# A change to a kernel

A Trainium2 kernel in Tile. Each change is traced through the code before it is run; then its result is given, and at the end why.

## The inputs

From the reference program:

~~~python
D_MODEL = 1024
BATCH = 1
SEQ = 512
DEPTH = 2
WINDOWS = (128, 512, 2048)
DILATIONS = (1, 4, 16)
N_GROUPS = 3
HEADS_PER_GROUP = 8
HEAD_DIM = 128
N_ATTN_HEADS = N_GROUPS * HEADS_PER_GROUP
ATTN_OUT_WIDTH = HEADS_PER_GROUP * HEAD_DIM
QKV_WIDTH = N_GROUPS * 3 * HEADS_PER_GROUP * HEAD_DIM
NUM_BUCKETS = 32
MAX_DISTANCE = 2048
LRU_WIDTH = D_MODEL
LRU_BLOCKS = 4
LRU_BLOCK_WIDTH = LRU_WIDTH // LRU_BLOCKS
LRU_CONV_WIDTH = 4
LRU_C = 8.0
D_FF = 3 * D_MODEL
FFN_CONV_WIDTH = 3
RMS_EPS = 1e-6
NEG_INF = -1e30
N_ATTN_LAYERS = (DEPTH + 1) // 2
N_LRU_LAYERS = DEPTH // 2
kernel_name = "hybrid_dilated_attn_rglru_convffn"
_drawn_inputs = setup_inputs
def setup_inputs(seed: int = 0) -> dict:
    key = jax.random.key(seed)
    ks = jax.random.split(key, 32)
    f32 = jnp.float32
    nrm = lambda k, shape, s: jax.random.normal(k, shape, f32) * s
    gain = lambda k: 1.0 + 0.05 * jax.random.normal(k, (DEPTH, D_MODEL), f32)
    a_target = jax.random.uniform(ks[20], (N_LRU_LAYERS, LRU_WIDTH), f32, 0.9, 0.999)
    p = a_target ** (1.0 / LRU_C)
    lam = jnp.log(p) - jnp.log1p(-p)
    return {
        "x": nrm(ks[0], (BATCH, SEQ, D_MODEL), 1.0),
        "norm_mix_pre": gain(ks[1]),
        "norm_mix_post": gain(ks[2]),
        "norm_ffn_pre": gain(ks[3]),
        "norm_ffn_post": gain(ks[4]),
        "rel_bias": nrm(ks[5], (NUM_BUCKETS, N_ATTN_HEADS), 0.5),
        "attn_w_qkv": nrm(ks[6], (N_ATTN_LAYERS, D_MODEL, QKV_WIDTH), D_MODEL ** -0.5),
        "attn_w_o": nrm(ks[7], (N_ATTN_LAYERS, ATTN_OUT_WIDTH, D_MODEL), ATTN_OUT_WIDTH ** -0.5),
        "lru_w_in": nrm(ks[8], (N_LRU_LAYERS, D_MODEL, 2 * LRU_WIDTH), D_MODEL ** -0.5),
        "lru_conv_w": nrm(ks[9], (N_LRU_LAYERS, LRU_CONV_WIDTH, LRU_WIDTH), LRU_CONV_WIDTH ** -0.5),
        "lru_conv_b": nrm(ks[10], (N_LRU_LAYERS, LRU_WIDTH), 0.02),
        "lru_ga_w": nrm(ks[11], (N_LRU_LAYERS, LRU_BLOCKS, LRU_BLOCK_WIDTH, LRU_BLOCK_WIDTH), LRU_BLOCK_WIDTH ** -0.5),
        "lru_ga_b": nrm(ks[12], (N_LRU_LAYERS, LRU_BLOCKS, LRU_BLOCK_WIDTH), 0.02),
        "lru_gx_w": nrm(ks[13], (N_LRU_LAYERS, LRU_BLOCKS, LRU_BLOCK_WIDTH, LRU_BLOCK_WIDTH), LRU_BLOCK_WIDTH ** -0.5),
        "lru_gx_b": nrm(ks[14], (N_LRU_LAYERS, LRU_BLOCKS, LRU_BLOCK_WIDTH), 0.02),
        "lru_lambda": lam,
        "lru_w_out": nrm(ks[15], (N_LRU_LAYERS, LRU_WIDTH, D_MODEL), LRU_WIDTH ** -0.5),
        "ffn_w_up": nrm(ks[16], (DEPTH, D_MODEL, 2 * D_FF), D_MODEL ** -0.5),
        "ffn_conv_w": nrm(ks[17], (DEPTH, FFN_CONV_WIDTH, 2 * D_FF), FFN_CONV_WIDTH ** -0.5),
        "ffn_conv_b": nrm(ks[18], (DEPTH, 2 * D_FF), 0.02),
        "ffn_w_down": nrm(ks[19], (DEPTH, D_FF, D_MODEL), D_FF ** -0.5),
    }
def setup_inputs(seed=0):
    import zlib
    import numpy as np
    out = dict(_drawn_inputs(seed))
    spreads = {}
    factors = {'lru_ga_b': 28.589, 'lru_gx_b': 8.0}
    for name, (base, spread) in spreads.items():
        noise = np.random.default_rng([zlib.crc32(name.encode()), seed]).standard_normal(out[name].shape)
        drawn = base * np.exp(spread * noise) if base else spread * noise
        out[name] = __import__('jax').numpy.asarray(drawn.astype(out[name].dtype))
    for name, factor in factors.items():
        out[name] = (out[name] * factor).astype(out[name].dtype)
    return out
~~~

## The kernel

This version passes the check below. Parts that the changes do not touch are left out, as marked.

~~~python
import math
from contextlib import ExitStack
import numpy as np
import concourse.bass as bass
import concourse.tile as tile
from concourse import mybir
from concourse.masks import make_identity
from concourse._compat import with_exitstack
F32 = mybir.dt.float32
F32R = mybir.dt.float32r
I32 = mybir.dt.int32
AF = mybir.ActivationFunctionType
ALU = mybir.AluOpType
AX = mybir.AxisListType
P = 128
S = 512
D = 1024
KD = D // P
HEADS = 8
HD = 128
D_FF = 3 * D
EPS = 1e-6
NEG = -1e30
BUCKETS = 32
MAX_DISTANCE = 2048
SCALE = HD**-0.5
TOE = 384
W_UNITS = 8
RAW_BUFS = 2
SLOTS = {"gate": 1, "pair": 2}
ADDED = ("first", "mix", "sum", "first1", "sum1")
GEN_BUFS = 29
TOE_BUFS = 2
CP_PAD = 8
WARM = 14
PAIRS = [([0, 1], False), ([2, 3], True), ([4, 5], True), ([6, 7], True), ([8, 9], True), ([10, 11], False)]
WIDE_STEPS = (1, 2, 2, 2)
TOKEN_PACE = (1, 1, 1, 1, 1, 1, 1, 1)
SHORT_ORDER = [
    ([0, 1], [0, 1, 2]), ([0], [3]), ([2, 3], [0]), ([1], [3]), ([2, 3], [1]), ([2], [2, 3]), ([3], [2, 3]),
]
LAST_ORDER = [
    ([0, 1], [0, 1, 2]), ([2], [0]), ([0], [3]), ([1], [3]), ([3], [0]), ([2, 3], [1]), ([2], [2, 3]), ([3], [2, 3]),
]
VALUE_STEPS = [("l", 1, 1), ("l", 2, 0), ("l", 2, 1), ("l", 3, 0), ("l", 3, 1), ("s", 0, 0)]
VALUE_STEPS += [("s", 0, 2), ("s", 0, 3), ("s", 1, 0), ("s", 1, 1), ("s", 1, 2), ("s", 1, 3)]
def _bucket(dist):
    max_exact = BUCKETS // 2
    d = np.maximum(dist, 1).astype(np.float64)
    large = max_exact + (
        np.log(d / max_exact) / np.log(MAX_DISTANCE / max_exact) * (BUCKETS - max_exact)
    ).astype(np.int32)
    large = np.minimum(large, BUCKETS - 1)
    return np.where(dist < max_exact, dist, large).astype(np.int32)
def _layout_constants():
    onehot = np.zeros((BUCKETS + 1, 3, TOE), np.float32)
    j = np.arange(TOE)
    n0, n1 = 255 - j, 127 - j
    rows = [
        np.where((n0 >= 0) & (n0 <= 128), _bucket(np.clip(n0, 0, 128)), BUCKETS),
        np.where((n1 >= 0) & (n1 <= 127), _bucket(np.clip(n1, 0, 127) * 4), BUCKETS),
        np.where((n1 >= 0) & (n1 <= 127) & (n1 % 4 == 0), _bucket(np.clip(n1, 0, 127) // 4 * 16), BUCKETS),
    ]
    for g in range(3):
        onehot[rows[g], g, j] = 1.0
    p = np.arange(P)
    e = np.zeros((P, 4, P), np.float32)
    for a in range(4):
        e[p, a, 32 * a + p // 4] = 1.0
    back = (p[:, None] % 32 == p[None, :] // 4).astype(np.float32)
    block = (p[:, None] // 32 == np.arange(4)[None, :]).astype(np.float32)
    res = (p[:, None] % 4 == np.arange(4)[None, :]).astype(np.float32)
    return {"c_onehot": onehot, "c_e": e, "c_back": back, "c_res": np.concatenate([res, block], 1)}
@with_exitstack
def kernel_body(
    ctx: ExitStack,
    tc: tile.TileContext,
    x: bass.AP,
    norm_mix_pre: bass.AP,
    norm_mix_post: bass.AP,
    norm_ffn_pre: bass.AP,
    norm_ffn_post: bass.AP,
    rel_bias: bass.AP,
    attn_w_qkv: bass.AP,
    attn_w_o: bass.AP,
    lru_w_in: bass.AP,
    lru_conv_w: bass.AP,
    lru_conv_b: bass.AP,
    lru_ga_w: bass.AP,
    lru_ga_b: bass.AP,
    lru_gx_w: bass.AP,
    lru_gx_b: bass.AP,
    lru_lambda: bass.AP,
    lru_w_out: bass.AP,
    ffn_w_up: bass.AP,
    ffn_conv_w: bass.AP,
    ffn_conv_b: bass.AP,
    ffn_w_down: bass.AP,
    c_onehot: bass.AP,
    c_e: bass.AP,
    c_back: bass.AP,
    c_res: bass.AP,
    out: bass.AP,
):
    nc = tc.nc
    ctx.enter_context(tc.manual_schedule())
    cp = ctx.enter_context(tc.tile_pool(name="cp", bufs=1))
    twice = cp.tile([P, CP_PAD], F32, tag="pad", name="pad")
    htp = ctx.enter_context(tc.tile_pool(name="htp", bufs=1))
    wp = ctx.enter_context(tc.tile_pool(name="wp", bufs=W_UNITS))
    gp = ctx.enter_context(tc.tile_pool(name="gp", bufs=GEN_BUFS))
    sp = ctx.enter_context(tc.tile_pool(name="sp", bufs=8))
    pp = ctx.enter_context(tc.tile_pool(name="pp", bufs=8, space=bass.MemoryType.PSUM))
    dp = ctx.enter_context(tc.tile_pool(name="dp", bufs=1, space=bass.MemoryType.DRAM))
    uid = [0]
    def nm(s):
        uid[0] += 1
        return f"{s}{uid[0]}"
    def gen(dt=F32, s="g"):
        return gp.tile([P, 512], dt, tag="g", name=nm(s))
    def psum(s="ps"):
        return pp.tile([P, 512], F32, tag="ps", name=nm(s))
    def small(cols, s="s"):
        return sp.tile([P, cols], F32, tag=f"s{cols}", name=nm(s))
    mm = nc.tensor.matmul
    ident = cp.tile([P, P], F32, tag="ident", name="ident")
    make_identity(nc, ident)
    xs_sb = []
    def load_x(t, cuts=1, src=None):
        xt = htp.tile([P, D], F32, tag="x", name=nm("x"), bufs=8)
        n = D // cuts
        for i in range(cuts):
            c = slice(i * n, (i + 1) * n)
            nc.sync.dma_start(xt[:, c], (x[0, t * P : (t + 1) * P, :] if src is None else src)[:, c])
        return xt
    def gains(*srcs, eng=nc.gpsimd):
        g = cp.tile([P, 2, D], F32, tag="gain", name=nm("gain"))
        for i, (src, layer) in enumerate(srcs):
            row = src[layer]
            eng.dma_start(g[:, i, :], bass.AP(tensor=row.tensor, offset=row.offset, ap=[[0, P], [1, D]]))
        return [g[:, i, :] for i in range(2)]
    def split(hi, lo, raw):
        nc.scalar.activation(hi, raw, AF.Copy)
        nc.vector.tensor_tensor(lo, raw, hi.bitcast(F32), op=ALU.subtract)
    plan = []
    state = {"dma": 0, "cv": 0, "live": 0, "next": 0, "read": 0, "rows": False, "hold": False, "slots": 4}
    raws, units, pieces = {}, {}, []
    sides, first_tiles = [], []
    total = {"open": True, "sum": None}
    finished, after = set(), {}
    def parts_of(kind, raw):
        if kind == "feat":
            return [raw[:, :, m * P : (m + 1) * P] for m in range(2)]
        if kind in ("first", "first1"):
            return []
        if kind == "left":
            total["left"] = raw
            return [raw[:, 0:4, :]]
        if kind == "mix":
            low_parts()
            nc.vector.tensor_tensor(raw, raw, total["left"][:, 0:4, :], op=ALU.add)
            return [raw, total["left"][:, 4:8, :]]
        if kind == "value" or kind == "sum" and raw.shape[2] == 512:
            return [raw[:, 2 * i : 2 * i + 2, :] for i in range(2)]
        if kind in SLOTS:
            return raw
        if kind == "rows":
            return [raw[:, i : i + 1, :] for i in range(2)]
        return [raw]
    def pump(limit=2, now=False):
        for _ in range(limit):
            while not pieces and state["cv"] < state["dma"]:
                i = state["cv"]
                pieces.extend((i, j, u) for j, u in enumerate(parts_of(plan[i][0], raws.pop(i))))
                state["cv"] += 1
            if pieces and state["live"] < W_UNITS:
                i, j, raw = pieces.pop(0)
                last = not pieces
                hi, lo = (
                    wp.tile([P] + list(raw.shape[1:]), F32R, tag=t, name=nm("w" + t)) for t in ("hi", "lo")
                )
                if i < 2 or now:
                    low_parts()
                    h = raw.shape[1] // 2
                    cuts = [(slice(None), slice(0, h)), (slice(None), slice(h, 2 * h))]
                    if raw.shape[1] == 1:
                        cuts = [(slice(None), slice(0, 1), slice(n, n + 512)) for n in (0, 512)]
                    for c in cuts:
                        split(hi[c], lo[c], raw[c])
                    finished.add((i, j))
                    if last:
                        done_reading(i)
                else:
                    nc.scalar.activation(hi, raw, AF.Copy)
                    low_parts()
                    late.append((i, j, lo, raw, hi, last))
                units[i, j] = (hi, lo)
                state["live"] += 1
            loads()
    late = []
    def low_parts():
        for i, j, lo, raw, hi, last in late:
            finished.add((i, j))
            nc.vector.tensor_tensor(lo, raw, hi.bitcast(F32), op=ALU.subtract)
            if last:
                done_reading(i)
        late.clear()
    def done_reading(i):
        kind = plan[i][0]
        if kind in SLOTS:
            state["slots"] += SLOTS[kind]
        elif kind not in ("left", "sum", "sum1"):
            state["read"] += 1
    def loads():
        while state["dma"] < len(plan):
            kind = plan[state["dma"]][0]
            if kind in ADDED:
                full = after.get(state["dma"], None) not in finished or not total["open"]
            elif kind in SLOTS:
                full = state["slots"] < SLOTS[kind]
            else:
                full = state["dma"] - state["read"] >= RAW_BUFS
            if full:
                break
            load()
    def sum_tile(cols):
        if total["sum"] is None:
            total["sum"] = cp.tile([P, 512 // cols, 4, cols], F32, tag="gain", name=nm("sum"))
        return total["sum"]
# ... lines 230 to 242 left out
    def load():
# ... lines 244 to 247 left out
        if kind in SLOTS:
            n = SLOTS[kind]
            raw = [htp.tile([P, kd // n, cols], F32, tag="x", name=nm("raw"), bufs=8) for _ in range(n)]
            state["read"] += 1
            state["slots"] -= n
        else:
            raw = wp.tile([P, kd, cols], F32, tag="raw", name=nm("raw"), bufs=RAW_BUFS)
# ... lines 255 to 269 left out
    def chunk():
        i = state["next"]
        state["next"] += 1
        return i
    def take(i, j):
        while (i, j) not in units:
            before = state["live"]
            pump(1, True)
            if before == state["live"]:
                low_parts()
                loads()
                pump(1, True)
            assert before != state["live"], (i, j, plan[i][0], state, total["open"])
        if any((i, j) == key[:2] for key in late):
            low_parts()
        return units[i, j]
    def done(n=1):
        state["live"] -= n
    def side(steps, delay=1, late=False):
        sides.append([delay, steps, late])
    def tick():
        run_sides(False)
        if not state["hold"]:
            pump(1 if state["live"] >= W_UNITS - 2 else 2)
        if state["rows"]:
            low_parts()
            loads()
        run_sides(True)
    def run_sides(late):
        for s in list(sides):
            if s[2] != late:
                continue
            s[0] -= 1
            if s[0] <= 0:
                try:
                    s[0] = next(s[1])
                except StopIteration:
                    sides.remove(s)
    def drain():
        while sides:
            tick()
    def w_part(w, r0, c0, kind, behind=None):
        plan.append((kind, 4, 256, [(w[r0 : r0 + 512, c0 : c0 + 256].rearrange("(k p) c -> p k c", p=P), 256)]))
        after[len(plan) - 1] = behind
    def w_cols(w, c0, kind="feat"):
        plan.append((kind, KD, 256, [(w[:, c0 : c0 + 256].rearrange("(k p) c -> p k c", p=P), KD)]))
    def w_value(w, *cuts):
        for i in range(2):
            rows = w[i * 512 : (i + 1) * 512, :]
            plan.append(
                ("value", 4, 512, [(rows[:, c0 : c0 + n].rearrange("(k p) c -> p k c", p=P), n) for c0, n in cuts])
            )
    def w_quarter(kind, w, i, cuts):
        rows = w[i * 512 : (i + 1) * 512, :]
        plan.append(
            (kind, 4, 512, [(rows[:, c0 : c0 + n].rearrange("(k p) c -> p k c", p=P), n) for c0, n in cuts])
        )
    def w_rows(w, r0, kind="rows"):
        plan.append((kind, 2, D, [(w[r0 : r0 + 256, :].rearrange("(k p) c -> p k c", p=P), 2)]))
    PASSES = [(0, 0), (0, 1), (1, 0)]
    def mm3(dst, l, r, start, stop):
        for n, (a, b) in enumerate(PASSES):
            mm(dst, l[a], r[b], start=start and n == 0, stop=stop and n == 2)
    def rms(parts, before=None, after=None):
# ... lines 334 to 349 left out
    def root_table():
        one = small(1)
        nc.scalar.activation(one, ident[:, 0:1], AF.Sqrt)
    def halves(ap):
        return [ap[:, 0:512], ap[:, 512:1024]]
    def new_hT():
        return tuple(htp.tile([P, KD, S], F32R, tag=f"hT{i}", name=nm(f"hT{i}")) for i in range(2))
    def prenorm(t, hT, g, wait):
        xh, gh = halves(xs_sb[t]), halves(g)
        xs = [gen(s="xs") for _ in range(2)]
        def gained(i):
            nc.vector.tensor_tensor(xs[i], xh[i], gh[i], op=ALU.mult)
        y, q = rms(xh, lambda: gained(0), lambda: gained(1))
        for i in range(2):
            nc.vector.tensor_scalar(xs[i], xs[i], y, q, op0=ALU.mult, op1=ALU.mult)
        yield wait
        transposed(t, xs, hT)
    def transposed(t, xs, hT, parts=(0, 1)):
        for i in parts:
            ps = psum("tr")
            for k in range(4):
                nc.tensor.transpose(ps[:, k * P : (k + 1) * P], xs[i][:, k * P : (k + 1) * P], ident)
            ps3 = ps.rearrange("p (k c) -> p k c", k=4)
            hi = hT[0][:, 4 * i : 4 * i + 4, t * P : (t + 1) * P]
            lo = hT[1][:, 4 * i : 4 * i + 4, t * P : (t + 1) * P]
            nc.scalar.activation(hi, ps3, AF.Copy)
            nc.vector.tensor_tensor(lo, ps3, hi.bitcast(F32), op=ALU.subtract)
# ... lines 377 to 408 left out
    def postnorm(t, banks, g, final):
        xh, gh = halves(xs_sb[t]), halves(g)
        u = [gen(s="post") for _ in range(2)]
        def gained(i):
            nc.vector.tensor_tensor(u[i], banks[i], gh[i], op=ALU.mult)
        y, q = rms(banks, lambda: gained(0), lambda: gained(1))
        nc.vector.tensor_tensor(y, y, q, op=ALU.mult)
        for i in range(2):
            nc.vector.scalar_tensor_tensor(xh[i], u[i], y, xh[i], op0=ALU.mult, op1=ALU.add)
            if final:
                nc.sync.dma_start(out[0, t * P : (t + 1) * P, i * 512 : (i + 1) * 512], xh[i])
    def norms(t, banks, post_g, pre_g, hT, spill):
        state["hold"] = t >= 2
        postnorm(t, banks, post_g, hT is None)
        if spill:
            nc.sync.dma_start(spill[t], xs_sb[t])
        if hT is not None:
            yield from prenorm(t, hT, pre_g, 3 if t == 3 else 4)
        if t == 3:
            state["hold"] = False
            total["open"] = True
    def feat(W, hT, dst, n0, n1):
        for k in range(KD):
            mm3(
                dst[:, n0:n1],
                [w[:, k, :] for w in W],
                [h[:, k, n0:n1] for h in hT],
                k == 0,
                k == KD - 1,
            )
    def corner(hT, i, j):
        return lambda a: hT[a][:, 4 * i : 4 * i + 4, j * 256 : (j + 1) * 256]
    def token_sums(hT):
# ... lines 442 to 448 left out
        def make(pace):
            pace = iter(pace)
            prior, rest = None, []
            for name in (3, 2, 4, 1):
                hi, lo = (htp.tile([P, 4, 256], F32R, tag="x", name=nm("T"), bufs=8) for _ in range(2))
# ... lines 454 to 477 left out
    def feat_tiles(n, hT, sink, halves=False, between=None):
        if halves:
            ids = [chunk() for _ in range(n)]
            W = {}
# ... lines 482 to 502 left out
    def rows_proj(nchunks, act, order, post, pre, spill=None):
        A = {}
        seq = []
        for _, cs in order:
            seq += [k for c in cs for k in (2 * c, 2 * c + 1) if k not in seq]
        def prep(n):
            for k in seq[:n]:
                a = None if k in A else act(k)
                if a:
                    A[k] = a
        def run():
            return rows_run(nchunks, A, prep, seq, order, post, pre, spill)
        return prep, run
    def rows_run(nchunks, A, prep, seq, order, post, pre, spill):
        total.update(open=False, sum=None)
        post_g, pre_g = gains(*[g for g in (post, pre) if g is not None])
        hT = new_hT() if pre is not None else None
        W, banks = {}, {}
        left = {}
        uses = {k: 8 for k in range(2 * nchunks)}
        root_table()
        state["rows"] = True
        for tiles, chunks in order:
            for c in chunks:
                if c not in W:
                    i = chunk()
                    W[c] = (i, 0), (i, 1)
                last = len(tiles) == 1
                if last:
                    prep(seq.index(2 * c) + 4)
                    loop = [[(tiles[0], i, kk) for i in range(2) for kk in range(2)]]
                else:
                    loop = [[(t, i, kk) for t in tiles for i in range(2)] for kk in range(2)]
                for n, part in enumerate(loop):
                    prep(seq.index(2 * c + n) + 3)
                    for t, i, kk in part:
                        k = 2 * c + kk
                        if t not in banks:
                            banks[t] = [psum("acc"), psum("acc")]
                            left[t] = [2 * nchunks, 2 * nchunks]
                        mm3(
                            banks[t][i],
                            [a[:, t * P : (t + 1) * P] for a in A[k]],
                            [v[:, 0, i * 512 : (i + 1) * 512] for v in take(*W[c][kk])],
                            left[t][i] == 2 * nchunks,
                            left[t][i] == 1,
                        )
                        left[t][i] -= 1
                        uses[k] -= 1
                        if not uses[k]:
                            done()
                    for t in tiles:
                        if left[t] == [0, 0]:
                            side(norms(t, banks[t], post_g, pre_g, hT, spill))
                    tick()
        state["rows"] = False
        return hT
    def act_split(srcs):
        def f(k):
            if isinstance(srcs, dict) and k not in srcs:
                return None
            hi, lo = gen(F32R, "ahi"), gen(F32R, "alo")
            split(hi, lo, srcs[k])
            return hi, lo
        return f
    def columns(parts):
        n = sum(c for _, c in parts)
        st = gen(s="st")
        at = 0
        for src, c in parts:
            nc.sync.dma_start(st[at : at + c, :P], src)
            at += c
        ps = psum("cols")
        nc.tensor.transpose(ps[:, :n], st[:n, :P], ident[:n, :n])
        res = cp.tile([P, n], F32, tag=f"cols{n}", name=nm("cols"), bufs=4 if n == 96 else 1)
        nc.vector.tensor_copy(res, ps[:, :n])
        return res
    ffn_cols, lru_cols = {}, []
    def feature_columns():
        v = lambda r: r.rearrange("(j p) -> j p", p=P)
        v2 = lambda r: r.rearrange("n (j p) -> (n j) p", p=P)
        cl = columns(
            [(v(lru_conv_w[0, k]), 8) for k in range(4)]
            + [(v(lru_conv_b[0]), 8), (v2(lru_ga_b[0]), 8), (v2(lru_gx_b[0]), 8), (v(lru_lambda[0]), 8)]
        )
        lam = cl[:, 56:64]
        la, z, sv, s2, qv = (small(8) for _ in range(5))
        c8 = cp.tile([P, 8], F32, tag="c8", name="c8")
        nc.vector.scalar_tensor_tensor(z, lam, -1.0, lam, op0=ALU.mult, op1=ALU.min)
        nc.scalar.activation(z, z, AF.Exp)
        nc.vector.tensor_scalar(sv, z, 2.0, None, op0=ALU.add)
        nc.vector.reciprocal(sv, sv)
        nc.vector.tensor_tensor(sv, sv, z, op=ALU.mult)
        nc.vector.tensor_tensor(s2, sv, sv, op=ALU.mult)
        nc.vector.tensor_scalar(qv, s2, 1.0 / 17.0, None, op0=ALU.mult)
        for n in (15, 13, 11, 9, 7, 5, 3):
            nc.vector.scalar_tensor_tensor(qv, qv, 1.0 / n, s2, op0=ALU.add, op1=ALU.mult)
        nc.vector.scalar_tensor_tensor(qv, qv, 1.0, sv, op0=ALU.add, op1=ALU.mult)
        nc.vector.tensor_scalar(la, lam, 0.0, 8.0, op0=ALU.min, op1=ALU.mult)
        nc.vector.scalar_tensor_tensor(c8, qv, -16.0, la, op0=ALU.mult, op1=ALU.add)
        nc.vector.tensor_scalar(cl[:, 56:64], c8, -1.0, None, op0=ALU.mult)
        nc.vector.tensor_scalar(twice, c8, 2.0, None, op0=ALU.mult)
        lru_cols.extend([cl, c8])
        yield 1
        for layer in range(2):
            cw, cb = ffn_conv_w[layer], ffn_conv_b[layer]
            ca = columns([(v(cw[0]), 48), (v(cw[1]), 48)])
            cc = columns([(v(cw[2]), 48), (v(cb), 48)])
            ffn_cols[layer] = (ca, cc)
            yield 1
    def ffn(layer, hT, post, pre, spill):
        ca, cc = ffn_cols[layer]
        def conv(ps, j):
            u = gen(s="u")
            nc.scalar.activation(
                u, ps, AF.Identity, scale=cc[:, j : j + 1], bias=cc[:, 48 + j : 49 + j]
            )
            for d, wc in ((1, ca[:, 48 + j : 49 + j]), (2, ca[:, j : j + 1])):
                nc.vector.scalar_tensor_tensor(
                    u[:, d:], ps[:, : S - d], wc, u[:, d:], op0=ALU.mult, op1=ALU.add
                )
            return u
        gv = {}
        def gated(b, ps, k):
            u = conv(ps, k if b < 2 else 24 + k)
            if b < 2:
                nc.scalar.activation(u, u, AF.Gelu_apprx_tanh)
            if k in gv:
                nc.vector.tensor_tensor(gv[k], gv[k], u, op=ALU.mult)
            else:
                gv[k] = u
        total_of, make = token_sums(hT)
        def sevenths(j):
            outs = {}
            def product(piece, act, *then):
                W = take(*piece)
                q = psum("vq")
                for n in range(2):
                    for k in range(4):
                        mm3(
                            q[:, n * 256 : (n + 1) * 256],
                            [w[:, k, n * P : (n + 1) * P] for w in W],
                            [act(a)[:, k, :] for a in range(2)],
                            k == 0,
                            k == 3,
                        )
                done()
                return q
            def out(p, s, a, q, op):
                if p not in outs:
                    outs[p] = [gen(s="w") for _ in range(2)]
                for n in range(2):
                    c = slice(n * 256, (n + 1) * 256)
                    nc.vector.tensor_tensor(outs[p][n][:, s * 256 : (s + 1) * 256], a[:, c], q[:, c], op=op)
            tt, add, sub = nc.vector.tensor_tensor, ALU.add, ALU.subtract
            c, y = gen(s="c"), gen(s="y")
            left = chunk()
            q = product((left, 0), corner(hT, 0, 0))
            nc.scalar.activation(c, q, AF.Copy)
            yield
            chunk()
            mix = chunk()
            q = product((mix, 0), total_of(3))
            tt(y, c, q, op=add)
            yield
            q = product((mix, 1), corner(hT, 1, 0))
            out(0, 0, c, q, add)
            yield
            q = product((chunk(), 0), total_of(2))
            tt(y, q, y, op=sub)
            tt(c, q, c, op=sub)
            yield
            chunk()
            q = product((chunk(), 0), total_of(4))
            out(1, 0, y, q, sub)
            yield
            q = product((chunk(), 0), corner(hT, 1, 1))
            tt(c, q, c, op=sub)
            yield
            q = product((chunk(), 0), total_of(1))
            out(1, 1, y, q, add)
            out(0, 1, c, q, sub)
            def ends():
                for p in range(2):
                    for n in range(2):
                        gated(0, outs[p][n], 2 * (j + p) + n)
                        yield 2
            side(ends())
        order = [([0, 1, 2, 3], range(9)), ([0], range(9, 12)), ([1], range(9, 12))]
        order += [([2, 3], [9]), ([2], [10, 11]), ([3], [10, 11])]
        prep, run = rows_proj(12, act_split(gv), order, post, pre)
        for js, wide in PAIRS:
            steps = sevenths(js[0]) if wide else None
            at = iter(WIDE_STEPS if wide else (0,) * 16)
            def between():
                for _ in range(next(at)):
                    next(steps, None)
                    tick()
            for j in js:
                if j == 11:
                    prep(3)
                if j == 1:
                    side(make(TOKEN_PACE))
                def sink(b, ps):
                    gated(2 if wide else b, ps, 2 * j + b % 2)
                feat_tiles(1 if wide else 2, hT, sink, j == 0, between)
        for t in range(4):
            xs_sb[t] = load_x(t, src=spill[t])
        return run()
    def attention(hT, post, pre, spill):
        e_sb = gen(s="e")
        back = cp.tile([P, P], F32, tag="back", name="back")
        res2 = cp.tile([P, 8], F32, tag="res", name="res")
        res, block = res2[:, 0:4], res2[:, 4:8]
        rowv = [dp.tile([8, TOE], F32, name=f"rowv{g}") for g in range(3)]
        skew = [dp.tile([8, P, TOE], F32, name=f"skew{g}") for g in range(3)]
        def biases():
            rb = cp.tile([BUCKETS + 1, 24], F32, tag="rb", name="rb")
            nc.gpsimd.memset(rb, NEG)
            nc.gpsimd.dma_start(rb[:BUCKETS, :], rel_bias)
            ohs = [gen(s="oh") for _ in range(3)]
            for g in range(3):
                nc.gpsimd.dma_start(ohs[g][: BUCKETS + 1, :TOE], c_onehot[:, g, :])
            yield 1
            for g in range(3):
                bv = gen(s="bv")
                ps = psum("bv")
                mm(ps[:8, :TOE], rb[:, g * 8 : (g + 1) * 8], ohs[g][: BUCKETS + 1, :TOE], start=True, stop=True)
                nc.vector.tensor_copy(bv[:8, :TOE], ps[:8, :TOE])
                nc.gpsimd.dma_start(rowv[g], bv[:8, :TOE])
                nc.gpsimd.dma_start(
                    skew[g],
                    bass.AP(tensor=rowv[g].tensor, offset=rowv[g].offset, ap=[[TOE, 8], [0, P], [1, TOE]]),
                )
                yield 3
            nc.gpsimd.dma_start(e_sb, c_e.rearrange("p a u -> p (a u)"))
            nc.gpsimd.dma_start(back, c_back)
            nc.gpsimd.dma_start(res2, c_res)
            yield 1
            yield from feature_columns()
        def toeplitz(dst, g, h, n):
            o = skew[g].offset + h * P * TOE + 127
            nc.gpsimd.dma_start(dst, bass.AP(tensor=skew[g].tensor, offset=o, ap=[[TOE - 1, P], [1, n]]))
        vrows = {}
        st0 = cp.tile([P, 4, 2, 8], F32, tag="st0", name="st0")
        o0 = []
        def qk(ps, scale, permute):
            o = gen(s="qk")
            dst = o.rearrange("p (r u) -> p r u", r=4) if permute else o
            src = ps.rearrange("p (u r) -> p r u", r=4) if permute else ps
            if scale is not None:
                nc.scalar.activation(dst, src, AF.Copy, scale=scale)
            else:
                nc.vector.tensor_copy(dst, src)
            return o
        def values(vs):
            ids = [chunk(), chunk()]
            banks = {}
            begin = first_tiles[0] if first_tiles else None
            for t in range(4):
                if begin and t < 2:
                    begin(t)
                banks[t] = psum("v")
                for u in range(4):
                    W = take(ids[u // 2], u % 2)
                    steps = [(k, a, b) for k in (2 * u, 2 * u + 1) for a, b in PASSES]
                    if begin and t == 0:
                        steps.sort(key=lambda s: PASSES.index(s[1:]))
                    for k, a, b in steps:
                        mm(
                            banks[t],
                            hT[a][:, k, t * P : (t + 1) * P],
                            W[b][:, k % 2, :],
                            start=(k, a, b) == (0, 0, 0),
                            stop=(k, a, b) == (KD - 1, 1, 0),
                        )
                    if t == 3 and u % 2:
                        done(2)
                if begin and t == 0:
                    continue
                if begin and t == 1:
                    begin(2)
                for u in (0, 1) if begin and t == 1 else (t,):
                    o = gen(s="v")
                    nc.scalar.activation(o, banks[u], AF.Copy)
                    vs.append(o)
                tick()
        def product(banks, act):
            i = chunk()
            for j in range(2):
                W = take(i, j)
                for u in range(2):
                    for k in range(2):
                        for n, (a, b) in enumerate(PASSES):
                            mm(
                                banks[u],
                                act(a)[:, 2 * j + k, u * P : (u + 1) * P],
                                W[b][:, k, :],
                                start=(j, k, n) == (0, 0, 0),
                                stop=(j, k, n) == (1, 1, 2),
                            )
                done()
        def value_steps(p0):
            vds = [dp.tile([S, 512], F32, name=f"vrows{p0 + i}") for i in range(2)]
            vrows.update({p0: vds[0], p0 + 1: vds[1]})
            def two():
                return [psum("vq") for _ in range(2)]
            def out(p, s, tiles):
                for u in range(2):
                    t = 2 * s + u
                    nc.sync.dma_start(vds[p][t * P : (t + 1) * P, :], tiles[u])
            def each(dst, a, b, op):
                for u in range(2):
                    nc.vector.tensor_tensor(dst[u], a[u], b[u], op=op)
            def steps():
                q = two()
                c = [gen(s="c") for _ in range(2)]
                product(q, corner(hT, 0, 0))
                for u in range(2):
                    nc.scalar.activation(c[u], q[u], AF.Copy)
                q = two()
                product(q, corner(hT, 1, 0))
                o = [gen(s="v") for _ in range(2)]
                each(o, c, q, ALU.add)
                out(0, 0, o)
                yield
                chunk()
                q = two()
                y = [gen(s="y") for _ in range(2)]
                product(q, total_of(3))
                each(y, c, q, ALU.add)
                yield
                q = two()
                product(q, total_of(2))
                each(y, q, y, ALU.subtract)
                each(c, q, c, ALU.subtract)
                yield
                q = two()
                product(q, corner(hT, 1, 1))
                each(c, q, c, ALU.subtract)
                yield
                q = two()
                product(q, total_of(4))
                o = [gen(s="v") for _ in range(2)]
                each(o, y, q, ALU.subtract)
                out(1, 0, o)
                yield
                chunk()
                q = two()
                product(q, total_of(1))
                each(y, y, q, ALU.add)
                each(c, c, q, ALU.subtract)
                out(1, 1, y)
                out(0, 1, c)
                yield
            return steps()
        def by_residue(vd, vs):
            for r in range(4):
                o = gen(s="vp")
                nc.sync.dma_start(o, vd.rearrange("(u r) c -> r u c", r=4)[r])
                vs.append(o)
        def qk_sink(q, k, permute):
            def f(b, ps):
                (q if b % 4 < 2 else k).append(qk(ps, SCALE if b % 4 < 2 else None, permute))
            return f
        def vtile(vs, t, part):
            return vs[t][:, part * P : (part + 1) * P]
        def scores(dst, ps, bias, mx):
            nc.vector.tensor_tensor_reduce(
                dst, ps, bias, scale=1.0, scalar=3 * NEG, op0=ALU.add, op1=ALU.max, accum_out=mx
            )
        def local(h, hh, q, k, v):
            T = gp.tile([P, 256], F32, tag="toe", name=nm("toe"), bufs=TOE_BUFS)
            toeplitz(T, 0, h, 256)
            L = [gen(s="L") for _ in range(2)]
# ... lines 878 to 920 left out
            od = dp.tile([P, 512], F32, name=f"o0d{h}")
            nc.sync.dma_start(od, o)
            o0.append(od)
        def strided(h, hh, qks, v, ahead=None):
# ... lines 925 to 929 left out
            def exps(L, neg, gi):
                for r in range(4):
                    c = slice(r * P, (r + 1) * P)
                    nc.scalar.activation(
                        L[:, c], L[:, c], AF.Exp, bias=neg[:, r : r + 1],
                        accum_out=s12[:, 4 * gi + r : 4 * gi + r + 1],
                    )
            for gi in range(2):
                q, k = qks[gi]
                T = gp.tile([P, 256], F32, tag="toe", name=nm("toe"), bufs=TOE_BUFS)
# ... lines 940 to 944 left out
                L = gen(s="L")
# ... lines 946 to 1021 left out
        def regroup():
# ... lines 1023 to 1033 left out
            st1 = cp.tile([P, 2, 8, 4], F32, tag="st1", name="st1")
            nc.vector.tensor_copy(st1.rearrange("p s h r -> p (s h r)"), pst[:, :64])
            st1_box.append(st1)
        total_of, make = token_sums(hT)
        build = biases()
        next(build)
        def one(g):
            yield next(g)
        def value_all():
            side(make([1] * 8), late=True)
            yield
            yield from value_steps(0)
            yield from value_steps(2)
        steps = value_all()
        def step(*at):
            if at in VALUE_STEPS:
                next(steps, None)
                tick()
        for hp in range(4):
# ... lines 1053 to 1059 left out
            if hp == 1:
                next(steps)
            sink = qk_sink(q, k, False)
            for j in range(2):
                feat_tiles(1, hT, lambda m, ps: sink(2 * j + m, ps))
# ... lines 1065 to 1068 left out
        prep, run = rows_proj(4, act_split(oT), LAST_ORDER, post, pre, spill)
# ... lines 1070 to 1099 left out
    def lru(hT, post, pre, spill):
        cl, c8 = lru_cols
        xb, xs = [], []
        def conv(ps, j):
            u = gen(s="xb")
            nc.scalar.activation(u, ps, AF.Identity, scale=cl[:, 24 + j : 25 + j], bias=cl[:, 32 + j : 33 + j])
            for d in (1, 2, 3):
                wc = cl[:, (3 - d) * 8 + j : (3 - d) * 8 + j + 1]
                nc.vector.scalar_tensor_tensor(
                    u[:, d:], ps[:, : S - d], wc, u[:, d:], op0=ALU.mult, op1=ALU.add
                )
            hi, lo = gen(F32R, "xhi"), gen(F32R, "xlo")
            split(hi, lo, u)
            xb.append(u)
            xs.append((hi, lo))
        hs, rs, gb = [], {}, []
        def gates(n):
            W = take(chunk(), 0)
            sg = {}
            for m in range(2):
                for gx in range(2):
                    ps = psum("gate")
                    for k in range(2):
                        mm3(ps, [w[:, 2 * gx + k, m * P : (m + 1) * P] for w in W], xs[2 * n + k], k == 0, k == 1)
                    j = 2 * n + m
                    o = gen(s="sig")
                    b0 = 40 + 8 * gx + j
                    nc.scalar.activation(o, ps, AF.Sigmoid, bias=cl[:, b0 : b0 + 1])
                    sg[gx, m] = o
                if m:
                    done()
                tick()
            for m in range(2):
                j = 2 * n + m
                nc.vector.tensor_tensor(xb[j], xb[j], sg[1, m], op=ALU.mult)
            rs[n] = [sg[0, m] for m in range(2)]
        def decay(ns):
            js = [2 * n + m for n in ns for m in range(2)]
            at = {}
            for j in js:
                r = rs[j // 2][j % 2]
                a, th = gen(s="a"), gen(s="th")
                nc.scalar.activation(a, r, AF.Exp, scale=c8[:, j : j + 1])
                nc.scalar.activation(th, r, AF.Tanh, scale=cl[:, 56 + j : 57 + j])
                nc.scalar.activation(r, r, AF.Exp, scale=twice[:, j : j + 1])
                at[j] = (a, th, r)
            for j in js:
                a, th, sq = at[j]
                nc.vector.scalar_tensor_tensor(th, sq, 1.0, th, op0=ALU.add, op1=ALU.mult)
                nc.vector.tensor_scalar(th, th, 0.0, None, op0=ALU.max)
            pump(1)
            for j in js:
                nc.scalar.activation(at[j][1], at[j][1], AF.Sqrt)
            for j in js:
                a, th, _ = at[j]
                nc.vector.tensor_tensor(th, th, xb[j], op=ALU.mult)
                nc.vector.tensor_tensor_scan(th, a, th, 0.0, op0=ALU.mult, op1=ALU.add)
                hs.append(th)
                gate(j)
        def gate(j):
            if j < len(hs) and j < len(gb):
                nc.vector.tensor_tensor(hs[j], hs[j], gb[j], op=ALU.mult)
        def gate_out(j2):
            def f(m, ps):
                u = gen(s="gb")
                nc.scalar.activation(u, ps, AF.Gelu_apprx_tanh)
                gb.append(u)
                gate(len(gb) - 1)
            feat_tiles(1, hT, f)
        feat_tiles(2, hT, lambda j, ps: conv(ps, j), True)
        feat_tiles(1, hT, lambda m, ps: conv(ps, 4 + m))
        gates(0)
        feat_tiles(1, hT, lambda m, ps: conv(ps, 6 + m))
        for n in (1, 2, 3):
            gates(n)
        decay((0, 1))
        gate_out(0)
        gate_out(1)
        prep, run = rows_proj(4, act_split(hs), SHORT_ORDER, post, pre, spill)
        prep(4)
        decay((2, 3))
        gate_out(2)
        gate_out(3)
        return run()
    qkv, w_in = attn_w_qkv[0], lru_w_in[0]
    def quarters(p0):
        def q(kind, i, f):
            return kind, qkv, i, [(g * 3 * D + 2 * D + (p0 + f) * 256, 256) for g in (1, 2)]
        return [
            [q("value", 0, 0), q("value", 1, 0)],
            [q("first", 0, 0), q("sum", 0, 1)],
            [q("sum", 1, 1)],
            [q("sum", 1, 0)],
            [q("value", 1, 1)],
            [q("first", 0, 1), q("sum", 1, 1)],
        ]
    parts = iter(quarters(0) + quarters(2))
    finished.add(None)
    chain = []
    def value_part(*at):
        if at in VALUE_STEPS:
            for q in next(parts):
                if q[0] in ("first", "sum"):
                    if chain:
                        after[len(plan)] = chain[-1]
                    if q[0] == "sum":
                        chain.append((len(plan), 1))
                w_quarter(*q)
    for hp in range(4):
        if hp % 2 == 0:
            w_value(qkv, (2 * D + hp * 256, 512))
        for j in range(2):
            w_cols(qkv, j * D + hp * 256)
            value_part("l", hp, j)
    for hp in range(4):
        for c, (g, j) in enumerate(((1, 0), (1, 1), (2, 0), (2, 1))):
            w_cols(qkv, g * 3 * D + j * D + hp * 256)
            value_part("s", hp, c)
    for c in range(4):
        w_rows(attn_w_o[0], c * 256)
    for layer in range(2):
        if layer:
            lru_parts = [("x", 0), ("x", 1), ("x", 2), ("g", 0), ("x", 3), ("g", 1), ("g", 2), ("g", 3)]
            for kind, n in lru_parts + [("b", n) for n in range(4)]:
                if kind == "g":
                    plan.append(("gate", 4, 256, [(w[0, n].rearrange("(k p) c -> p k c", p=P), 2) for w in (lru_ga_w, lru_gx_w)]))
                else:
                    w_cols(w_in, n * 256 + (D if kind == "b" else 0))
            for c in range(4):
                w_rows(lru_w_out[0], c * 256, "pair")
        w_up, ends = ffn_w_up[layer], {}
        for js, wide in PAIRS:
            if not wide:
                for j in js:
                    w_cols(w_up, j * 256)
                    w_cols(w_up, D_FF + j * 256)
                continue
            a, b = (j * 256 for j in js)
            n = len(plan)
            w_cols(w_up, D_FF + a)
            w_cols(w_up, a, "left")
            w_part(w_up, 0, b, "first", ends.get("sum"))
            plan.append(("mix", 4, 256, []))
            after[n + 3] = None
            w_cols(w_up, D_FF + b)
            w_part(w_up, 512, b, "sum", (n + 3, 0))
            w_part(w_up, 0, b, "first1", ends.get("sum1"))
            w_part(w_up, 512, b, "one")
            w_part(w_up, 512, a, "sum", (n + 5, 0))
            w_part(w_up, 512, b, "sum1")
            ends = {"sum": (n + 8, 0), "sum1": (n + 9, 0)}
        for c in range(12):
            w_rows(ffn_w_down[layer], c * 256)
    def warm_up():
        one, ps = gen(F32R, "one"), psum("warm")
        nc.vector.memset(one.bitcast(F32), 1.0)
        for _ in range(WARM):
            mm(ps, one[:, :P], one, start=True, stop=True)
    hT = new_hT()
    warm_up()
    root_table()
    xs_sb.append(load_x(0, 2))
    g = gains((norm_mix_pre, 0), eng=nc.sync)[0]
    load()
    for t in range(1, 4):
        xs_sb.append(load_x(t))
        if t == 1:
            load()
    norm_of = {t: first_norm(tiles, g) for t, tiles in ((0, [0]), (1, [1]), (2, [2, 3]))}
    def start(t):
        if t == 0:
            next(norm_of[0])
            xs = next(norm_of[0])
            pump(1)
            transposed(0, xs[0], hT, (0,))
            pump(1)
            transposed(0, xs[0], hT, (1,))
            pump(1)
            next(norm_of[1])
            pump(1)
        elif t == 1:
            transposed(1, next(norm_of[1])[1], hT)
            next(norm_of[2])
        else:
            xs = next(norm_of[2])
            transposed(2, xs[2], hT)
            transposed(3, xs[3], hT)
    first_tiles.append(start)
    spills = [[dp.tile([P, D], F32, name=f"xd{i}{t}") for t in range(4)] for i in range(2)]
    hT = attention(hT, (norm_mix_post, 0), (norm_ffn_pre, 0), spills[0])
    hT = ffn(0, hT, (norm_ffn_post, 0), (norm_mix_pre, 1), spills[0])
    hT = lru(hT, (norm_mix_post, 1), (norm_ffn_pre, 1), spills[1])
    ffn(1, hT, (norm_ffn_post, 1), None, spills[1])
    drain()
_INS = [
    "x", "norm_mix_pre", "norm_mix_post", "norm_ffn_pre", "norm_ffn_post", "rel_bias", "attn_w_qkv",
    "attn_w_o", "lru_w_in", "lru_conv_w", "lru_conv_b", "lru_ga_w", "lru_ga_b", "lru_gx_w", "lru_gx_b",
    "lru_lambda", "lru_w_out", "ffn_w_up", "ffn_conv_w", "ffn_conv_b", "ffn_w_down",
]
def kernel(**inputs):
    import numpy as _np
    import concourse.bacc as _bacc
    import concourse.tile as _tile
    from concourse import mybir as _mybir
    from concourse.bass_utils import run_bass_kernel_spmd as _run
    nc = _bacc.Bacc("TRN2", target_bir_lowering=False, num_devices=1, dynamic_dma_scratch_size=4096)
    arrays, args = {}, []
    consts = _layout_constants()
    for name, value in [(n, inputs[n]) for n in _INS] + list(consts.items()):
        a = _np.ascontiguousarray(value)
        arrays[f"in_{name}_dram"] = a
        args.append(nc.dram_tensor(f"in_{name}_dram", a.shape, _mybir.dt.from_np(a.dtype), kind="ExternalInput").ap())
    args.append(nc.dram_tensor("out_0_dram", (1, S, D), _mybir.dt.float32, kind="ExternalOutput").ap())
    with _tile.TileContext(nc) as tc:
        kernel_body(tc, *args)
    r = _run(nc, [arrays], core_ids=[0])
    return r.results[0]["out_0_dram"]
~~~

## The check

Each version is built for the chip and then run in the instruction-level simulator with its race detector on. The run must end, and the outputs must be finite and agree with the reference within bounds. A version can fail by a data race, a semaphore race, a deadlock, NaN or inf, wrong values, a read of memory that it has not written, or a refusal by the build. The simulator fills memory that was never written with NaN and refuses most reads of bytes that still belong to an earlier tile. Tile gives a tile its slot at its first write; tiles of one tag take their slots in the order in which the code first writes them, while other ready work may be reordered; a deadlock over slots is found when the kernel is built.

## Change 1, to the kernel above

~~~diff
--- before.py
+++ after.py
@@ -29,7 +29,7 @@
 RAW_BUFS = 2
 SLOTS = {"gate": 1, "pair": 2}
 ADDED = ("first", "mix", "sum", "first1", "sum1")
-GEN_BUFS = 29
+GEN_BUFS = 30
 TOE_BUFS = 2
 CP_PAD = 8
 WARM = 14
@@ -686,7 +686,7 @@
                 for p in range(2):
                     for n in range(2):
                         gated(0, outs[p][n], 2 * (j + p) + n)
-                        yield 2
+                        yield 3
             side(ends())
         order = [([0, 1, 2, 3], range(9)), ([0], range(9, 12)), ([1], range(9, 12))]
         order += [([2, 3], [9]), ([2], [10, 11]), ([3], [10, 11])]
@@ -1302,7 +1302,7 @@
     import concourse.tile as _tile
     from concourse import mybir as _mybir
     from concourse.bass_utils import run_bass_kernel_spmd as _run
-    nc = _bacc.Bacc("TRN2", target_bir_lowering=False, num_devices=1, dynamic_dma_scratch_size=4096)
+    nc = _bacc.Bacc("TRN2", target_bir_lowering=False, num_devices=1, dynamic_dma_scratch_size=2048)
     arrays, args = {}, []
     consts = _layout_constants()
     for name, value in [(n, inputs[n]) for n in _INS] + list(consts.items()):
~~~

### Trace

1. The diff, hunk by hunk.
 - `GEN_BUFS = 29` becomes 30: pool `gp`, tag "g", tiles [128, 512] of 4 bytes.
 - `yield 2` becomes `yield 3` in `ends()`: the ticks between the four `gated(0, outs[p][n], ...)` calls of a wide pair. It touches `outs`, `gv` and a conv temporary `u`, all tag "g".
 - `dynamic_dma_scratch_size` goes from 4096 to 2048: the SBUF carveout for descriptors of DMAs issued on `nc.gpsimd`.

2. Space. One more "g" slot costs 512 × 4 = 2048 bytes per partition. The Trainium skill's SBUF page gives the descriptor scratch as a per-partition carveout, so 4096 − 2048 returns 2048 bytes. The net is zero. "toe" tiles take their own tag with `bufs=TOE_BUFS` and do not grow with `GEN_BUFS`.

3. Timing of `ends()`. `side(ends())` starts with delay 1, and `run_sides` decrements once per tick. With T1 the tick after the seventh step, the gates were emitted at T1, T3, T5, T7 and are now at T1, T4, T7, T10. Each releases one `outs` tile. Can a later wide pair collide? `outs` is a fresh dictionary per `sevenths` call, and each side is its own list entry, so names do not mix.

4. Does slower release exhaust the slots? `feat_tiles` is partly left out; the count assumes one tick per feature tile. Pair [8, 9] opens with 16 `gv` tiles. At its step 5 it holds about 18 `gv`, `c` and `y`, four new `outs`, and at most one or two from pair [6, 7]: about 26, plus a `u`. At the first pair no earlier `outs` exist. This fits in 30.

5. The tight place is pair [10, 11]. It starts with 20 `gv` and four `outs`; T1 takes one and T4 another. After j=10 there are 22 `gv` and two `outs`. `prep(3)` at j=11 writes six hi/lo tiles and frees three raw ones: 19 + 6 + 2 = 27. The two new `gv` of j=11 make 29, and the conv `u` of the T7 gate 30; less the `outs` tile freed at T7: 28, with one conv `u` at 29. Under the old pace the last `outs` was gone here, so the held count was one lower. The added slot covers exactly that one tile.

6. First trips of `rows_run`: `prep(0 + 3)` adds nothing, the matmuls run, and `tick()` gives T10, where the last gate takes one `u` and frees the last `outs`. Then `prep(4)` adds two and frees one: about 28. Later trips keep three pairs ahead while raw tiles shrink, so occupancy falls.

7. Can `act(k)` read `gv[k]` before the delayed multiply? `gv[18]` and `gv[19]` exist from the sink with b=2, so the `k not in srcs` guard would not stop an early read. The order list gives `seq` = 0, 1, 2, ...; k=19 enters at `prep(20)`, around c=8, some seventeen ticks into `rows_run`. The gate for k=19 is at T10. `gv[0]` to `gv[2]` come from the narrow pair [0, 1]. The multiply precedes the split in code, and Tile orders the access.

8. Is 2048 enough for descriptors? The DMA page gives 16-byte descriptors in rings over 16 partitions per side. That is 16 × 2048 / 16 = 2048 descriptors a side, 128 per engine if split evenly. `gains` and `toeplitz` move 128 rows, at most 9 per engine when spread over 16. The largest is `skew[g]`: 8 × 128 = 1024 rows of 1536 bytes. On 16 engines it is 64 + 1 per engine, which fits.

9. Correction to step 8: the slowest source dim is 8, so by the page's rule k may be 8, giving 128 + 1 = 129 descriptors on an engine. The same page notes that some direct SWDGE copies get k = 16. The Trainium skill does not say how the ring is partitioned, nor how the builder bounds it. The 1024 rows are half the total capacity. This stays an open risk, of a refusal or a hang, not a shown fault.

10. Weighing. Space balances, the slot count rises by the tile the slower pace holds, and values keep their order. The riskiest new access is the `skew` DMA through the smaller carveout; next is the T10 gate, closed by `GEN_BUFS = 30`. The forecast is a pass, with the descriptor ring as the main doubt.

Verdict before the run: it passes the check (chance of passing: 66 in 100).

### Result

The version was refused by the build.

~~~text
ValueError: This dma_start needs 129 read and 129 write descriptors per DMA engine (8 in use): one per contiguous run of the last dimension, plus one for the semaphore. On the nc.gpsimd queue each engine's descriptor ring holds 127 (dynamic_dma_scratch_size / 16 - 1). Split it into several dma_starts, or make the runs longer. It runs on the largest number of engines, up to 16, that divides the size of the outermost dimension of size > 1 in both out and in_ (their shapes follow, out first): a multiple of 16 in both uses them all. Too many descriptors (out, then in_) for APs skew0_135 and rowv0_132 with shapes [1024, 1, 384] and [8, 128, 384]; aps [[384, 1024], [1, 1], [1, 384]] and [[384, 8], [0, 128], [1, 384]]
  Generated at kernel.py:733
  line 1313, in kernel: with _tile.TileContext(nc) as tc:
~~~

## Trying a fix

Step 9 found it: the `skew[g]` copy puts 128 + 1 = 129 read and 129 write descriptors on each of 8 engines. The message supplies the bound that step left open: 2048 / 16 - 1 = 127. The fix tried here: each copy carries fewer rows.

~~~diff
--- before.py
+++ after.py
@@ -731,8 +731,9 @@
                 nc.vector.tensor_copy(bv[:8, :TOE], ps[:8, :TOE])
                 nc.gpsimd.dma_start(rowv[g], bv[:8, :TOE])
-                nc.gpsimd.dma_start(
-                    skew[g],
-                    bass.AP(tensor=rowv[g].tensor, offset=rowv[g].offset, ap=[[TOE, 8], [0, P], [1, TOE]]),
-                )
+                for r0 in (0, 64):
+                    nc.gpsimd.dma_start(
+                        skew[g][:, r0 : r0 + 64, :],
+                        bass.AP(tensor=rowv[g].tensor, offset=rowv[g].offset, ap=[[TOE, 8], [0, 64], [1, TOE]]),
+                    )
                 yield 3
             nc.gpsimd.dma_start(e_sb, c_e.rearrange("p a u -> p (a u)"))
~~~

Each half moves 8 × 64 rows on 8 engines, 64 + 1 = 65 descriptors, below 127. The halves write disjoint rows, the source repeats the same `rowv[g]` rows, and Tile orders `toeplitz` after both. Two halves together need 130, so the second may have to wait for ring space. The carveout stays at 2048 and the SBUF total balances. What remains is the occupancy of the 30 slots under `yield 3`, which the refusal hid, and queue pressure in left-out lines. Chance of passing: 80 in 100.

The patched version passed the check.

The pass confirms that two copies of 8 × 64 rows per group fit at `dynamic_dma_scratch_size=2048`; it was simulated, not run on a chip. The patch cures the refusal and keeps all three lines of the change, at the price of six `skew` copies instead of three. It also shows `GEN_BUFS = 30` and `yield 3` passing together, but neither alone. The other printed `nc.gpsimd` copies need no mending: `gains` and `toeplitz` take 9 per engine.

## Why change 1 failed

The limit holds for one engine's ring: scratch / 16 − 1, as the message gives it. For a DMA without `accum_op` the need is the number of contiguous runs over the largest count up to 16 that divides both outermost sizes above 1, plus one for the semaphore; the divisor rule stands in the Trainium skill's DMA page and in the message. At the original 4096 the ring holds 255, which protected the same DMA in the passing kernel.

On a chip. The build refuses this version, so no program exists and nothing reaches a chip.

The trace in hindsight. Step 8 derived "128 per engine if split evenly" and then assumed 16 engines: "64 + 1 per engine, which fits". Step 9 corrected the need to "129 descriptors on an engine", but compared the total instead: "The 1024 rows are half the total capacity". Spare room in the rings of the eight idle engines does not help the eight in use. The need already exceeded step 8's figure, before the one further descriptor that the message subtracts.

The printed source pattern with outer size 8, the 16-byte descriptor, the divisor rule and step 8's even split were enough to expect this. Step 9 weakened the finding further by citing the page's exception of k = 16 for some direct copies, which the builder did not apply here. Step 10 then left as "the main doubt" what that arithmetic already spoke against.

The message names neither the space of step 2 nor the slot counts of steps 5 and 6. The patched version was built and ran with the same `GEN_BUFS = 30`, scratch size and `yield 3`, so the space and the slots suffice; the exact counts are not confirmed by a pass.

To carry over. When a change shrinks `dynamic_dma_scratch_size`, compute for each `nc.gpsimd` DMA without `accum_op` the runs per engine, using the largest count up to 16 that divides the outermost size above 1 of both sides, add one for the semaphore, and compare with scratch / 16 − 1 for one engine, never with a total over all engines.
